# A change to a kernel

A Trainium2 kernel in raw Bass. Each change is traced through the code before it is run; then its result is given, and at the end why.

## The inputs

From the reference program:

~~~python
D_MODEL = 1024
BATCH = 1
SEQ = 1024
DEPTH = 1
DEC_BATCH = 1
DEC_SEQ = 32
PAST_LEN = 128
CHUNK = 64
HEAD_DIM = 64
CONV_DIM = 256
CONV_K = 3
FOX_HEADS = 8
FOX_DIM = FOX_HEADS * HEAD_DIM
MEM_HEADS = 4
MEM_DIM = MEM_HEADS * HEAD_DIM
N_MEM = 256
MIX_DIM = CONV_DIM + FOX_DIM + MEM_DIM
IN_COLS = 3 * CONV_DIM + 3 * FOX_DIM + FOX_HEADS + MEM_DIM
D_FF = 2816
Q_BLOCK = 128
EPS = 1e-6
F32 = jnp.float32
kernel_name = 'hybrid_streaming_conv_fox_memory_step'
_drawn_inputs = setup_inputs
def setup_inputs(seed: int = 0) -> dict:
    key = jax.random.key(seed)
    ks = jax.random.split(key, 32)
    def nrm(k, shape, scale=1.0):
        return jax.random.normal(k, shape, F32) * scale
    def gain(k, n):
        return 1.0 + 0.02 * jax.random.normal(k, (DEPTH, n), F32)
    return {
        'x_prompt': nrm(ks[0], (BATCH, SEQ, D_MODEL)),
        'x_sample': nrm(ks[1], (DEC_BATCH, DEC_SEQ, D_MODEL)),
        'cache_fox_k': nrm(ks[2], (DEPTH, DEC_BATCH, PAST_LEN, FOX_HEADS, HEAD_DIM)),
        'cache_fox_v': nrm(ks[3], (DEPTH, DEC_BATCH, PAST_LEN, FOX_HEADS, HEAD_DIM)),
        'cache_fox_logf': jax.nn.log_sigmoid(2.0 + nrm(ks[4], (DEPTH, DEC_BATCH, PAST_LEN, FOX_HEADS), 0.5)),
        'state_conv': nrm(ks[5], (DEPTH, DEC_BATCH, CONV_K - 1, CONV_DIM)),
        'cache_mem_k': nrm(ks[6], (DEPTH, DEC_BATCH, N_MEM, MEM_HEADS, HEAD_DIM)),
        'cache_mem_v': nrm(ks[7], (DEPTH, DEC_BATCH, N_MEM, MEM_HEADS, HEAD_DIM)),
        'mem_prompt': nrm(ks[8], (BATCH, N_MEM, D_MODEL)),
        'norm_ffn1': gain(ks[9], D_MODEL),
        'w_ffn1_gate': nrm(ks[10], (DEPTH, D_MODEL, D_FF), D_MODEL ** -0.5),
        'w_ffn1_up': nrm(ks[11], (DEPTH, D_MODEL, D_FF), D_MODEL ** -0.5),
        'w_ffn1_down': nrm(ks[12], (DEPTH, D_FF, D_MODEL), D_FF ** -0.5),
        'norm_mix': gain(ks[13], D_MODEL),
        'w_in': nrm(ks[14], (DEPTH, D_MODEL, IN_COLS), D_MODEL ** -0.5),
        'b_forget': 2.0 + nrm(ks[15], (DEPTH, FOX_HEADS), 0.5),
        'conv_w': nrm(ks[16], (DEPTH, CONV_K, CONV_DIM), CONV_K ** -0.5),
        'conv_b': nrm(ks[17], (DEPTH, CONV_DIM), 0.02),
        'q_norm_fox': gain(ks[18], HEAD_DIM),
        'k_norm_fox': gain(ks[19], HEAD_DIM),
        'q_norm_mem': gain(ks[20], HEAD_DIM),
        'k_norm_mem': gain(ks[21], HEAD_DIM),
        'norm_mem': gain(ks[22], D_MODEL),
        'w_mem_kv': nrm(ks[23], (DEPTH, D_MODEL, 2 * MEM_DIM), D_MODEL ** -0.5),
        'w_out': nrm(ks[24], (DEPTH, MIX_DIM, D_MODEL), MIX_DIM ** -0.5),
        'norm_ffn2': gain(ks[25], D_MODEL),
        'w_ffn2_gate': nrm(ks[26], (DEPTH, D_MODEL, D_FF), D_MODEL ** -0.5),
        'w_ffn2_up': nrm(ks[27], (DEPTH, D_MODEL, D_FF), D_MODEL ** -0.5),
        'w_ffn2_down': nrm(ks[28], (DEPTH, D_FF, D_MODEL), D_FF ** -0.5),
        'norm_final': gain(ks[29], D_MODEL),
    }
def setup_inputs(seed=0):
    import zlib
    import numpy as np
    out = dict(_drawn_inputs(seed))
    spreads = {}
    factors = {'cache_fox_logf': 33.176,
     'norm_ffn1': 4.687,
     'conv_b': 34.477,
     'q_norm_fox': 48.733,
     'k_norm_fox': 7.917,
     'q_norm_mem': 8.0,
     'k_norm_mem': 11.071,
     'norm_mem': 2.786,
     'norm_ffn2': 7.963,
     'norm_final': 8.569,
     'state_conv': 3.53}
    for name, (base, spread) in spreads.items():
        noise = np.random.default_rng([zlib.crc32(name.encode()), seed]).standard_normal(out[name].shape)
        drawn = base * np.exp(spread * noise) if base else spread * noise
        out[name] = __import__('jax').numpy.asarray(drawn.astype(out[name].dtype))
    for name, factor in factors.items():
        out[name] = (out[name] * factor).astype(out[name].dtype)
    return out
~~~

## The kernel

This version passes the check below. Parts that the changes do not touch are left out, as marked.

~~~python
import concourse.bass as bass
import concourse.mybir as mybir
from concourse.alu_op_type import AluOpType as ALU
from contextlib import ExitStack, nullcontext
F32 = mybir.dt.float32
F32R = mybir.dt.float32r
BF16 = mybir.dt.bfloat16
ACT = mybir.ActivationFunctionType
AX = mybir.AxisListType
P = 128
EPS = 1e-6
MASKED = -1e30
EXP_LN_SET = "natural_log_exp_and_others"
SILU_SET = "silu_and_others"
def hybrid_step(nc, i, o):
# ... lines 16 to 23 left out
    FH = i["b_forget"].shape[1]
    FOX = FH * HD
    MEM = i["w_mem_kv"].shape[2] // 2
    T = SEQ + DEC
    KT = D // P
    PAIR = P // HD
    CHUNKS = [(0, 384), (384, 384), (768, T - 768)]
# ... lines 31 to 33 left out
    PT = SEQ // P
    NF = DFF // (2 * P)
    HALF, QC = T // 2, T // 4
# ... lines 37 to 44 left out
    with ctx:
        def sb(name, shape, dt=F32, scope=ctx):
            return scope.enter_context(nc.sbuf_tensor(name, shape, dt))
        def sem(name):
            return ctx.enter_context(nc.semaphore(name))
        PS = ctx.enter_context(nc.psum_tensor("banks", [P, 8 * 512], F32))
        def bank(b, n, rows=P):
            return PS[0:rows, 512 * b:512 * b + n]
# ... lines 53 to 59 left out
        whi = sb("w_hi", [P, 4, KT * P], F32R)
        wlo = sb("w_lo", [P, 4, KT * P], F32R)
        ident = sb("ident", [P, P])
        onesD = sb("ones_over_d", [P, P])
# ... lines 64 to 75 left out
        g1 = ExitStack()
        HH1 = sb("hforms1_hi", [P, 7, 4, QC], F32R, g1)
        HL1 = sb("hforms1_lo", [P, 7, 4, QC], F32R, g1)
        HH0 = sb("hforms0_hi", [P, 7, 4, QC], F32R, g1)
        HL0 = sb("hforms0_lo", [P, 7, 4, QC], F32R, g1)
        HH, HL = (HH0, HH1), (HL0, HL1)
        FT = sb("hforms_f32", [P, 2, 8, QC], F32, g1)
        nr = sb("ffn_rstd", [P, T], F32, g1)
        xst = sb("x_again", [P, 2, HALF], F32, g1)
# ... lines 85 to 90 stand in the diff
        cw = sb("m1_m5", [P, QC], F32, g1)
        cu2 = sb("m1_m6", [P, QC], F32, g1)
        g1.close()
        ax = ExitStack()
        KS1 = sb("k_hi_twice", [P, PAIR, KEYS], F32R, ax)
        KS2 = sb("k_lo_and_one", [P, PAIR, KEYS], F32R, ax)
        VO = sb("v_and_ones", [P, NT + 1, PAIR, P], F32, ax)
        ktok = sb("k_by_token", [P, NT, P], F32, ax)
        ax.close()
        xT = sb("xT", [P, KT, T])
# ... lines 101 to 104 left out
        sq2 = sb("ffn_squares", [P, 2, KT, QC], F32, g2)
        sb("rest_of_forms1", [P, 14 * 4 * QC - KT * T - 2 * KT * QC], F32, g2)
        g3 = ExitStack()
        xtoka = sb("x_by_token_a", [P, 5, D], F32, g3)
        g3.close()
        aca = sb("acts_a", [P, 7, 2, 2, HALF], F32R, g2)
        astg = sb("acts_f32", [P, 4, 2, HALF], F32, g2)
        acb = sb("acts_b", [P, 4, 2, 2, HALF], F32R, g2)
        g2.close()
        ms_ = ExitStack()
# ... lines 115 to 120 stand in the diff
        sb("beside_norm", [P, T], F32, n1s)
        nsq = sb("norm_squares", [P, KT, CN], F32, n1s)
        nsum = sb("norm_sum", [P, CN], F32, n1s)
# ... lines 124 to 126 left out
        n1s.close()
# ... lines 128 to 153 left out
        fs.close()
        PRT = sb("probsT", [P, 4, 512], F32, xs)
        junk = sb("scores_minusF", [P, SEQ], F32, xs)
        nF = sb("minusF", [P, PAIR, KEYS], F32, xs)
# ... lines 158 to 163 stand in the diff
        memh = sb("memT_hi", [P, KT, NMEM], F32R, ems)
        meml = sb("memT_lo", [P, KT, NMEM], F32R, ems)
        ems.close()
        mst = sb("mix_again", [P, 3, T], F32, es)
        es.close()
        memf = [b[:, 0:4 * NMEM].rearrange("p (k n) -> p k n", k=4) for b in (mixf, vT)]
        memtok = [raw[:, 3, :], memtok1[:, :]]
        ms_.close()
# ... lines 172 to 183 left out
        FFN = semaphores("ffn", "gate_loaded up_loaded gate_sums up_sums gate_hi up_hi gate_lo up_lo gate_sums_lo "
# ... lines 185 to 187 left out
        FNORM = semaphores("ffn_norm", "squares sums mean rough dve")
        NORM = {1: semaphores("norm", "squares sums mean taken rough dve hi lo")}
        fg = semaphores("forget", "wloaded wsplit proj dve act past turned copied stored")
        W = semaphores("w_mixer", "loaded hi lo")
        CONVS = semaphores("conv", "proj stored state_loaded act dve")
        A = semaphores("att", "ck_loaded cv_loaded minusF_loaded proj squares sums rough nrm vcopied cturned past khi kdve "
                       "qhi qlo tturned tcopied scores smax mturned mcopied keyed expd pv rough_sum mixed stored")
        s_init = sem("attention_constants")
        MIX = semaphores("mix", "stored loaded0 loaded1 loaded2 hi lo")
        OUT = semaphores("w_out", "loaded0 loaded1 loaded2 loaded3 hi lo done resid")
# ... lines 198 to 203 left out
        ATTEND = MIXER[ITER["conv"]:]
        NG = len(ATTEND)
# ... lines 206 to 213 left out
        def split3(eng, out, w_hi, w_lo, x_hi, x_lo, first, last, added=False):
            eng.matmul(out, w_hi, x_hi, start=first, stop=False, skip_group_check=added)
            eng.matmul(out, w_hi, x_lo, start=False, stop=False, skip_group_check=added)
            return eng.matmul(out, w_lo, x_hi, start=False, stop=last, skip_group_check=added)
# ... lines 218 to 220 left out
        PBANK = {"fox": [0, 1, 2, 3, 4, 5, 0, 1, 7], "mem": [0, 1, 2, 3, 4]}
        NORMED = {k: [n for n, u in enumerate(PROJ[k]) if u[0] != "v"] for k in PROJ}
        SUMS_IN = {"fox": {n: n - 1 for n in range(1, 7)}, "mem": {n: n - 1 for n in range(1, 5)}}
# ... lines 224 to 257 left out
        def key_blocks(kind):
            r = []
            for j in range(PAIR):
                for e, c in FULL[kind]:
                    lo = max(P * e, 512 * c) if kind == "fox" else 512 * c
# ... lines 263 to 274 left out
        BLOCKS = {k: key_blocks(k) for k in ("fox", "mem")}
# ... lines 276 to 279 left out
        SBANK = [2, 3, 6]
# ... lines 281 to 304 left out
        MBANK = 0
        DVE_SUMS = [(0, 1), (0, 1), (1,)]
        def sums_before(n, c):
# ... lines 308 to 313 stand in the diff
        XG = [(0, 1, 2), (3, 4), (5, 6, 7, 8)]
        XBANK = [0, 2, 0, 2, 0, 2, 0, 2, 0]
        LEAD = 8
# ... lines 317 to 319 left out
        NU, NS = NF + LEAD, 2 * NF
        FORMS_AT = [4 * kk + 2 for kk in range(4)]
# ... lines 322 to 348 left out
        DBANK = [6, 7, 0, 1, 2, 3, 4, 5]
        FRUNS = [(0,), (1, 2), (3, 4), (5, 6), (7,), (8,)]
        FBANK = [6, 0, 2, 4]
        FRUN = {t: r for r, ts in enumerate(FRUNS) for t in ts}
        def f_acts(r):
            return sum(2 * len(ts) + 2 for ts in FRUNS[:r])
        def f_dves(r):
            return sum(4 + 2 * len(ts) for ts in FRUNS[:r])
# ... lines 357 to 362 stand in the diff
            return aca[:, z_p] if z_p < 7 else acb[:, z_p - 7]
        @block.sync
        def _(sp):
            def load_x(c):
                for t in XG[c]:
                    s, n = TILES[t]
                    src = xp[s:s + n, :] if t < PT else xsm[:, :]
                    sp.dma_start(x_tokens(t, n), src).then_inc(x0[f"loaded{c}"], 16)
# ... lines 371 to 480 left out
            def load_mixer(v):
                kind, it = MIXER[v]
                src = {"conv": [(w_in, U0), (w_in, C0), (w_in, B0)], "fox": [(w_in, Q0), (w_in, K0), (w_in, V0)],
# ... lines 484 to 625 left out
        def _(pool):
# ... lines 627 to 642 left out
            def ffn(n):
                f = FFN
                for g, (z, dh) in enumerate(GROUPS):
                    for p in range(NF):
                        e = 4 * NF * n + NF * g + p
                        pool.wait_ge(f["wd_hi"], e + 1)
                        pool.tensor_tensor(wlo[:, e % 4, :], raw[:, e % 4, :], whi[:, e % 4, :].bitcast(F32), ALU.subtract)\
                            .then_inc(f["wd_lo"], 1)
# ... lines 651 to 694 left out
            for v in range(ITER["conv"] + 1, len(MIXER)):
                if v == len(MIXER) - ITER["mem"] + 1:
                    for h in range(2):
                        pool.wait_ge(mp["hi"], h + 1)
                        ks = slice(4 * h, 4 * h + 4)
# ... lines 700 to 709 left out
        def _(act):
# ... lines 711 to 728 left out
            def rough(sem_, at, ms, r0):
                act.activation(r0, ms, ACT.Ln, bias=epsc[0:ms.shape[0], 0:1]).then_inc(sem_, 1)
                act.wait_ge(sem_, at + 1)
                act.activation(r0, r0, ACT.Exp, scale=-0.5).then_inc(sem_, 1)
            def first_rough(n):
                N, w = NORM[n], CHUNKS[0][1]
                act.wait_ge(N["mean"], 1)
                act.activation(nsum[:, 0:w], bank(DBANK[0], w), ACT.Copy).then_inc(N["taken"], 1)
                act.wait_ge(N["taken"], 1)
                rough(N["rough"], 0, nsum[:, 0:w], nr0[:, 0:w])
            def norm_rough(n, c):
                N, w = NORM[n], CHUNKS[c][1]
                act.wait_ge(N["mean"], c + 1)
                act.wait_ge(N["dve"], 11 * c)
                rough(N["rough"], 2 * c, bank(MBANK + c, w), nr0[:, 0:w])
            def norm_hi(n, c, ks):
                N = NORM[n]
                s, w = CHUNKS[c]
                for k in ks:
                    act.wait_ge(N["dve"], 11 * c + 3 + k + 1)
                    act.activation(hh[:, k, s:s + w], hf[:, k % 4, 0:w], ACT.Copy).then_inc(N["hi"], 1)
# ... lines 750 to 759 left out
            def part_hi(which, u, part):
                f = FFN
                G, before = (GSLOT, 0) if which == "gate" else (USLOT, 4)
                r = raw[:, :, :].rearrange("p a (h n) -> p (a h) n", n=4 * P)
# ... lines 764 to 770 stand in the diff
                    src = r[:, at:at + 1, :]
                if part < 2 and u % NU:
                    act.wait_ge(f[f"{which}_done"], 7 * LAST[u - 1] + q + n)
                elif part >= 2 and which == "gate" and u % NU:
                    act.wait_ge(f["up_done"], 7 * LAST[u - 1] + q + n)
                elif part >= 2 and which == "up":
                    act.wait_ge(f["gate_done"], 7 * LAST[u] + q + n)
                act.activation(slots(whi, wxh, G[q], n), src, ACT.Copy).then_inc(f[f"{which}_hi"], 1)
            def first_copy(which, s, b0):
# ... lines 780 to 784 left out
                act.activation(ca[:, :], bank(b0, QC), ACT.Copy).then_inc(f[f"{which}_m1"], 1)
            def silu_11(s, b0):
# ... lines 787 to 790 left out
                act.activation(gq[:, s % 2, 0, :], bank(b0, QC), ACT.Silu).then_inc(f["silu"], 1)
# ... lines 792 to 796 left out
            def forms_hi(n, z, kk):
                f = FFN
                m = 8 * n + 4 * z + kk
                act.wait_ge(f["forms"], 6 * m + 6)
# ... lines 801 to 817 stand in the diff
                act.wait_ge(f[f"act_loaded{m % 4}"], 16 * (m // 4) + 16)
                if z:
                    act.wait_ge(f["down_done"], 4 * NF * n + NF + p + 1)
                elif p == 0:
                    act.wait_ge(f["up_done"], 7 * (NS * n + NS - LEAD))
                elif p == 7:
                    act.wait_ge(f["stored"], 16 * (NS * n + NS))
                act.activation(acts(p)[:, 0, :, :], astg[:, m % 4, :, :], ACT.Copy).then_inc(f["act_hi"], 1)
            def wd_hi(n, g, p):
# ... lines 827 to 835 left out
                act.activation(whi[:, e % 4, :], raw[:, e % 4, :], ACT.Copy).then_inc(f["wd_hi"], 1)
            def ffn(n, ready, weights_free, more_free):
# ... lines 838 to 856 stand in the diff
                more_free()
                part_hi("gate", u0, 4)
                half_rough(n, 2)
                half_rough(n, 3)
                nc.scalar.preload_act_table_set(SILU_SET)
                gate_before = None
                for w, (which, u, s, z, b0, first, last) in enumerate(PRODUCTS[n]):
# ... lines 864 to 943 left out
            def mix_hi(b):
                if b < KT - 1:
                    act.wait_ge(MIX[f"loaded{b % 3}"], 16 * (b // 3) + 16)
                    src = mst[:, b % 3, :]
                else:
                    act.wait_ge(A["mixed"], 18 * NG)
                    src = mixf[:, :]
                act.activation(hh[:, b, :], src, ACT.Copy).then_inc(MIX["hi"], 1)
            def attend(g):
# ... lines 953 to 979 left out
                def tokens(q):
# ... lines 981 to 983 left out
                    src = PS[0:n, 512 * b + at:512 * b + at + nt * P].rearrange("p (t n) -> p t n", t=nt)
# ... lines 985 to 987 left out
                    for j in range(PAIR):
                        mm = act.activation(VO[0:n, t0:t0 + nt, j, half_rows(j)], src[:, :, half_rows(j)], ACT.Copy)
# ... lines 990 to 1002 left out
                def exps(n):
# ... lines 1004 to 1008 left out
                    src = bank(SBANK[n % 3], w, kr)
# ... lines 1010 to 1072 left out
                done = 0
# ... lines 1074 to 1092 left out
            for g in range(NG):
                if ATTEND[g] == ("mem", 0):
                    act.wait_ge(mp["loaded"], 32)
                    for t in range(2):
                        if t:
                            act.wait_ge(mp["act"], t)
                        act.activation(memsq[:, :], memtok[t], ACT.Square, accum_out=tiny[:, t:t + 1]).then_inc(mp["act"], 1)
                    act.wait_ge(mp["dve"], 1)
                    rough(mp["act"], 2, tiny[:, 2:4], tiny[:, 14:16])
                attend(g)
# ... lines 1103 to 1109 stand in the diff
                    n = TILES[t][1]
                    act.wait_ge(fin["turned"], 2 * t + 2)
                    if r > 1 and x == 0:
# ... lines 1113 to 1122 left out
        def _(dve):
# ... lines 1124 to 1129 left out
            def rstd(sem_, at, ms, r0, r):
                dve.scalar_tensor_tensor(r, ms, EPS, r0, ALU.add, ALU.mult).then_inc(sem_, 1)
                dve.wait_ge(sem_, at + 1)
                dve.scalar_tensor_tensor(r, r, -0.5, r0, ALU.mult, ALU.mult).then_inc(sem_, 1)
                dve.wait_ge(sem_, at + 2)
                dve.scalar_tensor_tensor(r, r, 1.5, r0, ALU.add, ALU.mult).then_inc(sem_, 1)
                dve.wait_ge(sem_, at + 3)
            def chunk_sums(n, c):
# ... lines 1138 to 1144 left out
                dve.wait_ge(N["sums"], 3 * c + 2)
                if c:
                    dve.wait_ge(N["mean"], c)
                    dve.wait_ge(N["dve"], 3)
                dve.tensor_tensor(nsum[:, 0:w], nsq[:, 0, 0:w], nsq[:, 1, 0:w], ALU.add).then_inc(N["sums"], 1)
            def norm_rstd(n, c):
                N, w = NORM[n], CHUNKS[c][1]
                dve.wait_ge(N["rough"], 2 * c + 2)
# ... lines 1153 to 1156 left out
            def norm_chunk(n, c):
# ... lines 1158 to 1161 left out
                def lo(k):
                    dve.wait_ge(N["hi"], KT * c + k + 1)
                    dve.tensor_tensor(hl[:, k, s:s + w], hf[:, k % 4, 0:w], hh[:, k, s:s + w].bitcast(F32),
                                      ALU.subtract).then_inc(N["lo"], 1)
                for k in range(KT):
                    if KT * c + k >= 4:
                        dve.wait_ge(N["lo"], KT * c + k - 3)
                    dve.scalar_tensor_tensor(hf[:, k % 4, 0:w], xT[:, k, s:s + w], gain[:, n, k:k + 1],
                                             nrm[:, 0:w], ALU.mult, ALU.mult).then_inc(N["dve"], 1)
                    if k >= 2:
                        lo(k - 2)
# ... lines 1173 to 1179 stand in the diff
                S = f[f"{which}_sums"]
                other, j = ("up", u - 1) if which == "gate" else ("gate", u)
                if part == 0:
# ... lines 1183 to 1186 left out
                    dve.tensor_tensor(SS[:, 1, :], A21, A22, ALU.add).then_inc(S, 1)
                    dve.tensor_tensor(SS[:, 2, :], A11, A21, ALU.subtract).then_inc(S, 1)
                else:
                    dve.wait_ge(S, 4 * u + 1)
                    dve.tensor_tensor(SS[:, 0, :], SS[:, 1, :], A11, ALU.subtract).then_inc(S, 1)
# ... lines 1192 to 1198 stand in the diff
                at = quad + (0 if which == "gate" else 4)
                dve.wait_ge(f[f"{which}_hi"], 5 * u + (1, 3, 5)[part])
# ... lines 1201 to 1207 stand in the diff
                dve.tensor_tensor(slots(wlo, wxl, slot, 2), SS[:, 2 * part:2 * part + 2, :],
                                  slots(whi, wxh, slot, 2).bitcast(F32), ALU.subtract)\
                   .then_inc(f[f"{which}_sums_lo"], 1)
            def combine(which, s, b0, step):
                f = FFN
                C, D = f[f"{which}_c"], f[f"{which}_done"]
                X, Y, Z = (bank(b0 + b, QC) for b in range(3))
                out = gq[:, s % 2] if which == "gate" else actf
                if step == 0:
                    dve.wait_ge(f[f"{which}_m1"], s + 1)
                    dve.wait_ge(D, 7 * s + 2)
                    dve.tensor_tensor(cu2[:, :], ca[:, :], Y, ALU.add).then_inc(C, 1)
                elif step == 1:
                    dve.wait_ge(D, 7 * s + 3)
                    dve.tensor_tensor(cw[:, :], ca[:, :], Z, ALU.add).then_inc(C, 1)
                elif step == 2:
# ... lines 1224 to 1229 left out
                    dve.tensor_tensor(out[:, 3, :], cw[:, :], Y, ALU.add).then_inc(C, 1)
                elif step == 3:
                    dve.wait_ge(D, 7 * s + 6)
                    dve.wait_ge(C, 5 * s + 1)
                    dve.tensor_tensor(out[:, 1, :], cu2[:, :], Z, ALU.add).then_inc(C, 1)
                else:
                    dve.wait_ge(D, 7 * s + 7)
                    dve.tensor_tensor(out[:, 2, :], ca[:, :], Y, ALU.add).then_inc(C, 1)
            def multiply(s, b0, q):
                f = FFN
                if q == 0:
# ... lines 1241 to 1244 left out
                    dve.tensor_tensor(actf[:, 0, :], gq[:, s % 2, 0, :], bank(b0, QC), ALU.mult).then_inc(f["prod"], 1)
                    return
                dve.wait_ge(f["silu"], 4 * s + 4)
                dve.wait_ge(f["up_c"], 5 * s + {3: 3, 1: 4, 2: 5}[q])
# ... lines 1249 to 1256 stand in the diff
                dve.tensor_tensor(q[:, 0:2, :], q[:, 0:2, :], q[:, 2:4, :], ALU.add).then_inc(N["sums"], 1)
                dve.wait_ge(N["sums"], at + 2)
                dve.tensor_tensor(q[:, 4, :], q[:, 0, :], q[:, 1, :], ALU.add).then_inc(N["sums"], 1)
            def half_rstd(n, c):
                N = FNORM
                s = QC * c
# ... lines 1263 to 1269 stand in the diff
                s = HALF * z
                q = FT[:, m % 2]
                if a == 0:
# ... lines 1273 to 1275 left out
                    dve.wait_ge(FNORM["dve"], 12 * n + 6 * z + 6)
                    if z:
                        dve.wait_ge(f["again"], 16 * (4 * n + kk + 1))
                first, last = ((0, 7), (3, 5))[a]
                k = kk + 4 * a
# ... lines 1281 to 1287 stand in the diff
                F, at = FFN["forms"], 6 * m
                q = FT[:, m % 2]
                if part == 0:
# ... lines 1291 to 1298 left out
            def forms(n, z, kk):
                forms_normed(n, z, kk, 0)
                forms_normed(n, z, kk, 1)
                forms_sums(n, z, kk, 0)
                forms_sums(n, z, kk, 1)
            def forms_lo(n, z, kk, qs=(0, 7)):
                f = FFN
                m = 8 * n + 4 * z + kk
                dve.wait_ge(f["forms_hi"], m + 1)
                r = slice(*qs)
# ... lines 1309 to 1316 stand in the diff
                forms_lo(n, 0, 1)
                forms(n, 0, 3)
# ... lines 1319 to 1326 left out
            def add_down(n, g):
# ... lines 1328 to 1331 left out
                for e in range(8):
                    d, c = 4 * dh + e // 2, e % 2
                    s = HALF * z + QC * c
# ... lines 1335 to 1338 left out
                    dve.scalar_tensor_tensor(xT[:, d, s:s + QC], bank(DBANK[e], QC), 0.5, xT[:, d, s:s + QC],
                                             ALU.mult, ALU.add).then_inc(f["resid"], 1)
# ... lines 1341 to 1355 stand in the diff
                    if first:
                        part_lo(which, u, 1)
                        sums_lo(which, u, 1)
                        part_lo(which, u, 2)
                    combine(which, s, b0, 0)
                    combine(which, s, b0, 1)
                    if nxt and first:
                        sums(*nxt, 0)
# ... lines 1364 to 1482 left out
            def mix_lo(b):
                src = mst[:, b % 3, :] if b < KT - 1 else mixf[:, :]
                dve.wait_ge(MIX["hi"], b + 1)
                dve.tensor_tensor(hl[:, b, :], src, hh[:, b, :].bitcast(F32), ALU.subtract).then_inc(MIX["lo"], 1)
            def attend(g):
# ... lines 1488 to 1538 left out
                def mixed(x):
# ... lines 1540 to 1544 left out
                    dve.tensor_tensor(lt[l, 0:w], PS[l, b:b + w], lr[l, 0:w], ALU.mult).then_inc(A["mixed"], 1)
# ... lines 1546 to 1555 left out
                for m in range(NSQ[kind]):
# ... lines 1557 to 1560 left out
                    if kind == "mem" and it == 0 and m == 0:
                        dve.wait_ge(MIX["stored"], 16 * (ITER["conv"] + g))
# ... lines 1563 to 1579 left out
            for g in range(NG):
                if ATTEND[g] == ("mem", 0):
# ... lines 1582 to 1584 left out
                    rstd(mp["dve"], 1, tiny[:, 2:4], tiny[:, 14:16], tiny[:, 12:14])
                    for t in range(2):
                        dve.tensor_scalar(memtok[t], memtok[t], tiny[:, 12 + t:13 + t], None, ALU.mult)\
                           .then_inc(mp["scaled"], 1)
                attend(g)
# ... lines 1590 to 1601 stand in the diff
                at = f_dves(r)
                k = len(tiles)
                dve.wait_ge(fin["act"], f_acts(r) + 2 * k)
                if r:
                    dve.wait_ge(fin["dve"], at)
                dve.tensor_tensor(f_cols(r, 4), f_cols(r, 0), f_cols(r, 2), ALU.add).then_inc(fin["dve"], 1)
# ... lines 1608 to 1619 left out
        def _(pe):
            pe.wait_ge(s_const, 12)
            def x_turn(t):
# ... lines 1623 to 1628 left out
                for k in range(KT):
                    b = 512 * (XBANK[t] + k // 4) + P * (k % 4)
                    mm = pe.transpose(PS[:, b:b + n], x_tokens(t, n)[:, k * P:(k + 1) * P], ident[0:n, 0:n])
                    if k % 4 == 3:
                        mm.then_inc(x0["turned"], 1)
            def norm_mean(n, c):
                w = CHUNKS[c][1]
                if c not in DVE_SUMS[n]:
                    pe.wait_ge(NORM[n]["squares"], c + 1)
                    for k in range(KT):
                        mm = pe.matmul(bank(MBANK + c, w), onesD[:, :], nsq[:, k, 0:w], start=k == 0,
                                       stop=k == KT - 1)
                    mm.then_inc(NORM[n]["mean"], 1)
                    return
                pe.wait_ge(NORM[n]["sums"], sums_before(n, c) + 3)
                pe.matmul(bank(MBANK + c, w), onesD[:, :], nsum[:, 0:w], start=True, stop=True).then_inc(NORM[n]["mean"], 1)
            def product(b, block, x_hi, x_lo, s, w, fresh=None, steps=range(KT), between=lambda: None):
                for k in steps:
                    if k == SUMS_AT:
                        between()
                    if fresh:
                        n, c = fresh
                        pe.wait_ge(NORM[n]["lo"], KT * c + k + 1)
                    ks = slice(k * P, (k + 1) * P)
                    mm = split3(pe, bank(b, w), whi[:, block, ks], wlo[:, block, ks], x_hi[:, k, s:s + w],
                                x_lo[:, k, s:s + w], k == 0, k == KT - 1)
# ... lines 1655 to 1669 stand in the diff
                old = earlier(which, s)
                def ready(q):
                    if q in (0, 3, 6):
                        pe.wait_ge(f[f"{which}_lo"], 3 * u + 1 + q // 3)
                    elif q in (1, 4):
                        pe.wait_ge(f[f"{which}_sums_lo"], 2 * u + 1 + q // 4)
                    if old and q == 0:
                        pe.wait_ge(f["silu" if old[0] == "gate" else "prod"], 4 * old[2] + 1)
# ... lines 1678 to 1683 left out
                def part(q, kk):
                    w_hi, w_lo = slots(whi, wxh, G[q], 1), slots(wlo, wxl, G[q], 1)
                    pe.wait_ge(f["forms_lo"], 8 * n + 4 * z + kk + 1)
                    ks = slice(kk * P, (kk + 1) * P)
                    mm = split3(pe, bank(b0 + CHAIN[q], QC), w_hi[:, 0, ks], w_lo[:, 0, ks], HH[z][:, q, kk, :],
                                HL[z][:, q, kk, :], q < 3 and kk == 0, kk == 3, q >= 3)
                    if kk == 3:
                        mm.then_inc(D, 1)
# ... lines 1692 to 1703 left out
            def down_group(n, g):
# ... lines 1705 to 1713 left out
                for p in range(NF):
# ... lines 1715 to 1719 left out
                    for j in range(2):
                        first, last = p == 0 and j == 0, p == NF - 1 and j == 1
                        for x in (1, 2, 3, 4, 5, 6, 7, 0) if first and mean_first else range(8):
# ... lines 1723 to 1736 left out
                            mm = split3(pe, bank(DBANK[x], QC), whi[:, e % 4, ws], wlo[:, e % 4, ws],
# ... lines 1738 to 1741 left out
            def ffn(n):
                for w, (which, u, s, z, b0, first, last) in enumerate(PRODUCTS[n]):
                    pair_product(n, which, u, s, z, b0, w == 0)
                for g in range(4):
                    down_group(n, g)
# ... lines 1747 to 1755 left out
            def forget_gates():
                pe.wait_ge(fg["wsplit"], 6)
                for c, (s, w) in enumerate(CHUNKS):
                    consumed(ITER["conv"] - 1, c + 1)
                    for k in range(KT):
                        mm = split3(pe, bank(5 + c, w), wfh[:, k, :], wfl[:, k, :], hh[:, k, s:s + w],
# ... lines 1762 to 1792 left out
            def turn_memory():
                pe.wait_ge(mp["scaled"], 2)
                for k in range(KT):
                    for t in range(2):
                        b = 512 * TOK_BANK[k // 2] + NMEM * (k % 2) + t * P
                        mm = pe.transpose(PS[:, b:b + P], memtok[t][:, k * P:(k + 1) * P], ident[:, :])
                    if k % 2:
                        mm.then_inc(mp["turned"], 1)
            def attend(g):
# ... lines 1802 to 1858 left out
                def scores(n):
# ... lines 1860 to 1875 left out
                    for c in range(0, w, 512):
# ... lines 1877 to 1880 left out
                        if diag:
                            mm = pe.matmul(PS[0:rows, base + w - rows:base + w], identb[0:rows, 0:rows],
# ... lines 1883 to 1892 left out
                def turn_four(j, h):
# ... lines 1894 to 1905 left out
                    for t in range(4):
                        mm = turn_max(2 + PT * j + 4 * h + t, (2, 3, 7, 7)[2 * j + h], t * P)
                    mm.then_inc(A["mturned"], 1)
                def keyed(n):
                    j, kc, kr, vo, q0, w, ob, oc, first, last, diag = BLOCKS[kind][n]
# ... lines 1911 to 1920 left out
                    mm = pe.matmul(dst, KS2[:, j, kc:kc + kr], Q2[:, j, q0:q0 + w], start=False, stop=not diag)
                    if diag:
                        mm = pe.matmul(PS[0:kr, at:at + kr], maskb[0:kr, 0:kr], identb[0:kr, 0:kr], start=False, stop=True)
# ... lines 1924 to 1926 left out
                def last_v(steps):
                    s, w = span(kind, 8)
                    for k in steps:
                        if k == 0:
                            pe.wait_ge(A["smax"], 18 * g + 9)
                        mm = product(PBANK[kind][8], w_slot(v, 2), hh, hl, s, w, None, (k,))
                        if k == KT - 1:
                            mm.then_inc(A["proj"], 1)
                def weigh(n):
                    j, kc, kr, vo, q0, w, ob, oc, first, last, diag = BLOCKS[kind][n]
# ... lines 1937 to 1947 left out
                for n, (what, b, c) in enumerate(PROJ[kind]):
# ... lines 1949 to 1958 left out
                    sums = (lambda m=SUMS_IN[kind][n]: head_sums(m)) if n in SUMS_IN[kind] else (lambda: None)
# ... lines 1960 to 1998 left out
                for n in range(NB[kind] + 2):
# ... lines 2000 to 2011 left out
                    for h in range(2):
                        if n == TURN2[kind][h]:
# ... lines 2014 to 2038 stand in the diff
                pe.wait_ge(FFN["resid"], 58 + 2 * t if t < 4 else 64)
                if t >= 4:
                    pe.wait_ge(fin["dve"], f_dves(FRUN[t - 4]) + 4 + 2 * (t - 4 - FRUNS[FRUN[t - 4]][0]) + 2)
                for k in range(KT):
                    b = 512 * (FBANK[t % 4] + k // 4) + P * (k % 4)
                    mm = pe.transpose(PS[0:n, b:b + P], xT[:, k, s:s + n], ident[:, :])
                    if k % 4 == 3:
                        mm.then_inc(fin["turned"], 1)
# ... lines 2047 to 2072 left out
~~~

## The check

Each version is built for the chip and then run in the instruction-level simulator with its race detector on. The run must end, and the outputs must be finite and agree with the reference within bounds. A version can fail by a data race, a semaphore race, a deadlock, NaN or inf, wrong values, a read of memory that it has not written, or a refusal by the build. The simulator fills memory that was never written with NaN and refuses most reads of bytes that still belong to an earlier tile. The race detector takes semaphore waits and drains, with what follows from them, as order. Queue order serves between TensorE's matmuls and transposes, except in the row-tile case below; on another engine it does not order a compute instruction's write after an earlier compute instruction's read, whatever the distance. It also counts as data races, when nothing orders them, two engines on one PSUM bank and 32-partition quadrant, reads included; two matmuls from different row tiles of one tiling mode into one bank and quadrant; and two Pool instructions in which different Q7 cores both read or both write the same 16 partitions, the cores being counted from each operand's start partition. A wait on an engine's compute instruction covers its earlier compute instructions. Most reads of SBUF or PSUM bytes last written under another tensor's name are refused, padding included.

## Change 1, to the kernel above

~~~diff
--- before.py
+++ after.py
@@ -85,6 +85,11 @@
         SS = sb("w_sums", [P, 4, 4 * P], F32, g1)
         wxh = sb("w_more_hi", [P, 2, 4 * P], F32R, g1)
         wxl = sb("w_more_lo", [P, 2, 4 * P], F32R, g1)
+        ge = ExitStack()
+        sb("beside_first_sums", [P, 64], F32, ge)
+        SSE = sb("first_w_sums", [P, 4, 4 * P], F32, ge)
+        nre = sb("first_rstd", [P, HALF], F32, ge)
+        ge.close()
         gq = sb("silu_gate", [P, 2, 4, QC], F32, g1)
         actf = sb("act_f32", [P, 4, QC], F32, g1)
         ca = sb("m1", [P, QC], F32, g1)
@@ -115,6 +120,9 @@
         hh = sb("h_hi", [P, KT, T], F32R, ms_)
         hl = sb("h_lo", [P, KT, T], F32R, ms_)
         mixf = sb("mix_f32", [P, T], F32, ms_)
+        sqs = ExitStack()
+        sqe = sb("first_squares", [P, 2, KT, QC], F32, sqs)
+        sqs.close()
         vT = sb("vT", [P, T], F32, ms_)
         qT = sb("qT", [P, T], F32, ms_)
         n1s = ExitStack()
@@ -158,6 +166,7 @@
         xs.close()
         es = ExitStack()
         sb("beside_sums", [P, 2 * 512 + HD + 20], F32, es)
+        sb("beside_forms", [P, 140], F32, es)
         woh = sb("w_out_hi", [P, 4, D], F32R, es)
         wol = sb("w_out_lo", [P, 4, D], F32R, es)
         ems = ExitStack()
@@ -308,6 +317,8 @@
             return 3 * sum(x < c for x in DVE_SUMS[n])
         TOK_BANK = [3, 4, 5, 7]
         OBANK = [0, 1, 2, 3, 4, 5, 6, 7]
+        def out_bank(c, d):
+            return OBANK[d % 4 if c == 2 else d]
         GSLOT = [0, 1, 2, 3, 4, 5, 6]
         USLOT = [7, 8, 9, 3, 4, 5, 6]
         CHAIN = [0, 1, 2, 0, 1, 2, 1]
@@ -357,6 +368,12 @@
         def f_cols(r, first):
             c = 8 * (r % 2) + first
             return tiny[:, c:c + len(FRUNS[r])]
+        def squares_of(n, c):
+            return (sqe if n else FT)[:, c] if c < 2 else sq2[:, c - 2]
+        def rstd_of(n, s, w):
+            return nre[:, s:s + w] if n and s + w <= HALF else nr[:, s:s + w]
+        def sums_of(which, u):
+            return SSE if which == "gate" and u == NU else SS
         def x_tokens(t, n):
             return xtoka[0:n, t, :] if t < 5 else xtokb[0:n, t - 5, :]
         def acts(z_p):
@@ -764,7 +781,7 @@
                 q, n = ((0, 1), (1, 2), (3, 1), (4, 2), (6, 1))[part]
                 if part in (1, 3):
                     act.wait_ge(f[f"{which}_sums"], 4 * u + (3 if part == 1 else 4))
-                    src = SS[:, 0:2, :] if part == 1 else SS[:, 2:4, :]
+                    src = sums_of(which, u)[:, 0:2, :] if part == 1 else sums_of(which, u)[:, 2:4, :]
                 else:
                     act.wait_ge(f[f"{which}_loaded"], 32 * u + 32)
                     at = before + {0: 0, 2: 1, 4: 3}[part]
@@ -801,17 +818,17 @@
                 if z:
                     act.wait_ge(f["spilled0"], 16 * n + 16)
                     act.wait_ge(f["spilled1"], 16 * n + 16)
+                elif n and kk == 0:
+                    act.wait_ge(OUT["done"], 3 * KT)
                 act.activation(HH[z][:, :, kk, :], FT[:, m % 2, 0:7, :], ACT.Copy).then_inc(f["forms_hi"], 1)
-            def squares_of(c):
-                return FT[:, c] if c < 2 else sq2[:, c - 2]
             def half_squares(n, c, ready):
                 ready(c)
                 s = QC * c
-                act.activation(squares_of(c), xT[:, :, s:s + QC], ACT.Square).then_inc(FNORM["squares"], 1)
+                act.activation(squares_of(n, c), xT[:, :, s:s + QC], ACT.Square).then_inc(FNORM["squares"], 1)
             def half_rough(n, c):
                 N = FNORM
                 act.wait_ge(N["mean"], 4 * n + c + 1)
-                rough(N["rough"], 8 * n + 2 * c, bank(4 + c, QC), squares_of(c)[:, 5, :])
+                rough(N["rough"], 8 * n + 2 * c, bank(4 + c, QC), squares_of(n, c)[:, 5, :])
             def act_hi(n, z, p):
                 f = FFN
                 m = 2 * NF * n + NF * z + p
@@ -838,19 +855,27 @@
                 f, u0 = FFN, NU * n
                 half_squares(n, 0, ready)
                 half_squares(n, 1, ready)
+                if n:
+                    half_rough(n, 0)
+                    half_rough(n, 1)
                 weights_free()
                 part_hi("gate", u0, 0)
                 part_hi("gate", u0, 1)
-                half_rough(n, 0)
-                half_rough(n, 1)
-                part_hi("gate", u0, 2)
-                part_hi("gate", u0, 3)
+                if n == 0:
+                    half_rough(n, 0)
+                    half_rough(n, 1)
+                    part_hi("gate", u0, 2)
+                    part_hi("gate", u0, 3)
                 if n == 0:
                     for t in XG[2]:
                         x_copy(t)
                 forms_hi(n, 0, 0)
+                if n:
+                    part_hi("gate", u0, 2)
                 half_squares(n, 2, ready)
                 forms_hi(n, 0, 1)
+                if n:
+                    part_hi("gate", u0, 3)
                 half_squares(n, 3, ready)
                 forms_hi(n, 0, 2)
                 forms_hi(n, 0, 3)
@@ -1103,7 +1128,8 @@
             for b in range(4, KT):
                 mix_hi(b)
                 w_out_hi(b)
-            ffn(1, lambda c: act.wait_ge(OUT["resid"], 24), lambda: None, lambda: None)
+            ffn(1, lambda c: act.wait_ge(OUT["resid"], 2 * KT if c < 2 else 3 * KT),
+                lambda: act.wait_ge(OUT["done"], 2 * KT + 5), lambda: None)
             nc.scalar.preload_act_table_set(EXP_LN_SET)
             for r, tiles in enumerate(FRUNS):
                 for x, t in enumerate(tiles):
@@ -1173,7 +1199,7 @@
                 lo(KT - 2)
                 lo(KT - 1)
             def sums(which, u, part):
-                f = FFN
+                f, SS = FFN, sums_of(which, u)
                 r = raw[:, :, :].rearrange("p a (h n) -> p (a h) n", n=4 * P)
                 at = 0 if which == "gate" else 4
                 A11, A12, A21, A22 = (r[:, at + q, :] for q in range(4))
@@ -1192,7 +1218,7 @@
                     dve.wait_ge(S, 4 * u + 3)
                     dve.tensor_tensor(SS[:, 3, :], A12, SS[:, 0, :], ALU.subtract).then_inc(S, 1)
             def part_lo(which, u, part):
-                f = FFN
+                f, SS = FFN, sums_of(which, u)
                 quad, q = ((0, 0), (1, 3), (3, 6))[part]
                 slot = (GSLOT if which == "gate" else USLOT)[q]
                 r = raw[:, :, :].rearrange("p a (h n) -> p (a h) n", n=4 * P)
@@ -1201,7 +1227,7 @@
                 dve.tensor_tensor(slots(wlo, wxl, slot, 1), r[:, at:at + 1, :],
                                    slots(whi, wxh, slot, 1).bitcast(F32), ALU.subtract).then_inc(f[f"{which}_lo"], 1)
             def sums_lo(which, u, part):
-                f = FFN
+                f, SS = FFN, sums_of(which, u)
                 slot = (GSLOT if which == "gate" else USLOT)[1 + 3 * part]
                 dve.wait_ge(f[f"{which}_hi"], 5 * u + 2 + 2 * part)
                 dve.wait_ge(f[f"{which}_sums"], 4 * u + 4)
@@ -1249,8 +1275,8 @@
                 dve.tensor_tensor(actf[:, q, :], actf[:, q, :], gq[:, s % 2, q, :], ALU.mult).then_inc(f["prod"], 1)
             def half_sums(n, c):
                 N = FNORM
-                q = FT[:, c]
-                at = 3 * (n + c)
+                q = squares_of(n, c)
+                at = 3 * (2 * n + c)
                 dve.wait_ge(N["squares"], 4 * n + c + 1)
                 dve.tensor_tensor(q[:, 0:4, :], q[:, 0:4, :], q[:, 4:8, :], ALU.add).then_inc(N["sums"], 1)
                 dve.wait_ge(N["sums"], at + 1)
@@ -1263,7 +1289,7 @@
                 dve.wait_ge(N["rough"], 8 * n + 2 * c + 2)
                 if c:
                     dve.wait_ge(N["dve"], 12 * n + 3 * c)
-                rstd(N["dve"], 12 * n + 3 * c, bank(4 + c, QC), (FT[:, c] if c < 2 else sq2[:, c - 2])[:, 5, :], nr[:, s:s + QC])
+                rstd(N["dve"], 12 * n + 3 * c, bank(4 + c, QC), squares_of(n, c)[:, 5, :], rstd_of(n, s, QC))
             def forms_normed(n, z, kk, a):
                 f = FFN
                 m = 8 * n + 4 * z + kk
@@ -1281,7 +1307,7 @@
                 x = xst[:, a, :] if z else xT[:, k, 0:HALF]
                 dve.scalar_tensor_tensor(q[:, first:last + 1:last - first, :], x.rearrange("p (h n) -> p h n", h=2),
                                          gain[:, 2 * n, k:k + 1],
-                                         nr[:, s:s + HALF].rearrange("p (h n) -> p h n", h=2),
+                                         rstd_of(n, s, HALF).rearrange("p (h n) -> p h n", h=2),
                                          ALU.mult, ALU.mult).then_inc(f["forms"], 1)
             def forms_sums(n, z, kk, part):
                 m = 8 * n + 4 * z + kk
@@ -1309,8 +1335,16 @@
                 lo = dve.tensor_tensor(HL[z][:, r, kk, :], FT[:, m % 2, r, :], HH[z][:, r, kk, :].bitcast(F32), ALU.subtract)
                 if qs[1] == 7:
                     lo.then_inc(f["forms_lo"], 1)
+            def out_resid(m0, m1):
+                for m in range(m0, m1):
+                    c, d = divmod(m, KT)
+                    s, w = CHUNKS[c]
+                    dve.wait_ge(OUT["done"], m + 1)
+                    dve.tensor_tensor(xT[:, d, s:s + w], xT[:, d, s:s + w], bank(out_bank(c, d), w), ALU.add)\
+                       .then_inc(OUT["resid"], 1)
             def four_forms(n):
-                forms(n, 0, 0)
+                if n == 0:
+                    forms(n, 0, 0)
                 forms(n, 0, 1)
                 forms_lo(n, 0, 0)
                 forms(n, 0, 2)
@@ -1341,15 +1375,26 @@
             def ffn(n, ready):
                 f, u0 = FFN, NU * n
                 ready()
+                if n:
+                    half_sums(n, 0)
+                    half_sums(n, 1)
                 sums("gate", u0, 0)
                 sums("gate", u0, 1)
                 if n == 0:
-                    half_sums(0, 0)
-                half_sums(n, 1)
-                part_lo("gate", u0, 0)
-                sums_lo("gate", u0, 0)
+                    half_sums(n, 0)
+                    half_sums(n, 1)
+                    part_lo("gate", u0, 0)
+                    sums_lo("gate", u0, 0)
+                else:
+                    out_resid(2 * KT, 2 * KT + 4)
                 half_rstd(n, 0)
                 half_rstd(n, 1)
+                if n:
+                    forms(n, 0, 0)
+                    out_resid(2 * KT + 4, 2 * KT + 5)
+                    part_lo("gate", u0, 0)
+                    sums_lo("gate", u0, 0)
+                    out_resid(2 * KT + 5, 3 * KT)
                 four_forms(n)
                 for w, (which, u, s, z, b0, first, last) in enumerate(PRODUCTS[n]):
                     nxt = next_run(which, u)
@@ -1590,12 +1635,7 @@
             for b in range(4, KT):
                 mix_lo(b)
             dve.wait_ge(s_xback, 16)
-            for m in range(3 * KT):
-                c, d = divmod(m, KT)
-                s, w = CHUNKS[c]
-                dve.wait_ge(OUT["done"], m + 1)
-                dve.tensor_tensor(xT[:, d, s:s + w], xT[:, d, s:s + w], bank(OBANK[d], w), ALU.add)\
-                   .then_inc(OUT["resid"], 1)
+            out_resid(0, 2 * KT)
             ffn(1, lambda: None)
             dve.wait_ge(fin["gain"], 16)
             for r, tiles in enumerate(FRUNS):
@@ -1655,15 +1695,16 @@
                 return mm
             def half_mean(n, c):
                 N = FNORM
-                q = FT[:, c] if c < 2 else sq2[:, c - 2]
+                q = squares_of(n, c)
                 pe.wait_ge(N["squares"], 4 * n + c + 1)
                 for k in range(KT):
                     mm = pe.matmul(bank(4 + c, QC), onesD[:, :], q[:, k, :], start=k == 0, stop=k == KT - 1)
                 mm.then_inc(N["mean"], 1)
             def half_mean_of_sum(n, c):
                 N = FNORM
-                pe.wait_ge(N["sums"], 3 * (n + c) + 3)
-                pe.matmul(bank(4 + c, QC), onesD[:, :], FT[:, c, 4, :], start=True, stop=True).then_inc(N["mean"], 1)
+                pe.wait_ge(N["sums"], 3 * (2 * n + c) + 3)
+                pe.matmul(bank(4 + c, QC), onesD[:, :], squares_of(n, c)[:, 4, :], start=True, stop=True)\
+                  .then_inc(N["mean"], 1)
             def pair_product(n, which, u, s, z, b0, by_block):
                 f = FFN
                 G, D, C = GSLOT if which == "gate" else USLOT, f[f"{which}_done"], f[f"{which}_c"]
@@ -2014,25 +2055,36 @@
                             turn_four(1, h)
             for g in range(NG):
                 attend(g)
-            for c, (s, w) in enumerate(CHUNKS):
+            def out_product(c, d, ks):
+                s, w = CHUNKS[c]
+                if ks[0] == 0 and c == 1:
+                    pe.wait_ge(OUT["resid"], d + 1)
+                elif ks[0] == 0 and c == 2:
+                    pe.wait_ge(OUT["resid"], KT * (1 + d // 4) + d % 4 + 1)
+                elif ks[0] == 0 and OBANK[d] not in SBANK:
+                    pe.wait_ge(A["mixed"], 18 * (NG - 1) + {0: 12, 1: 6, 4: 15, 5: 18, 7: 9}[OBANK[d]])
+                for k in ks:
+                    if c == 0:
+                        pe.wait_ge(OUT["lo"], k + 1)
+                        pe.wait_ge(MIX["lo"], k + 1)
+                    h, l = (whi, wlo) if k < 4 else (woh, wol)
+                    ds = slice(d * P, (d + 1) * P)
+                    mm = split3(pe, bank(out_bank(c, d), w), h[:, k % 4, ds], l[:, k % 4, ds], hh[:, k, s:s + w],
+                                hl[:, k, s:s + w], k == 0, k == KT - 1)
+                if ks[-1] == KT - 1:
+                    mm.then_inc(OUT["done"], 1)
+            for c in range(2):
                 for ks in ((0, 1, 2, 3), (4, 5, 6), (7,)):
                     for d in range(KT):
-                        if ks[0] == 0 and c:
-                            pe.wait_ge(OUT["resid"], KT * (c - 1) + d + 1)
-                        elif ks[0] == 0 and OBANK[d] not in SBANK:
-                            pe.wait_ge(A["mixed"], 18 * (NG - 1) + {0: 12, 1: 6, 4: 15, 5: 18, 7: 9}[OBANK[d]])
-                        for k in ks:
-                            if c == 0:
-                                pe.wait_ge(OUT["lo"], k + 1)
-                                pe.wait_ge(MIX["lo"], k + 1)
-                            h, l = (whi, wlo) if k < 4 else (woh, wol)
-                            ds = slice(d * P, (d + 1) * P)
-                            mm = split3(pe, bank(OBANK[d], w), h[:, k % 4, ds], l[:, k % 4, ds], hh[:, k, s:s + w],
-                                        hl[:, k, s:s + w], k == 0, k == KT - 1)
-                        if ks[0] == 7:
-                            mm.then_inc(OUT["done"], 1)
-            half_mean(1, 0)
-            half_mean_of_sum(1, 1)
+                        out_product(c, d, ks)
+            for first in (0, 4):
+                for ks in ((0, 1, 2, 3), (4, 5, 6, 7)):
+                    for d in range(first, first + 4):
+                        out_product(2, d, ks)
+                if first == 0:
+                    for c in range(2):
+                        half_mean_of_sum(1, c)
+            pe.wait_ge(OUT["resid"], 3 * KT)
             ffn(1)
             for t in range(NT):
                 s, n = TILES[t]
~~~

### Trace

**Step 1, the hunks.**
- SBUF: `SSE` and `nre` go under `gq`/`actf`; `sqe` goes under `vT`, `qT` and what follows; `beside_forms`, of 560 B, moves `woh`/`wol` and the tensors after them.
- `out_bank` maps chunk 2 to banks 0..3. `squares_of`, `rstd_of` and `sums_of` select the new tensors.
- ACT: `part_hi` sources, a new `OUT["done"]` wait in `forms_hi`, a new order in `ffn(1)`, `ready` at 16 or 24, `weights_free` at 21.
- DVE: `sums`, `part_lo`, `sums_lo` use `sums_of`; `half_sums` counts from 3*(2n+c); `out_resid` is split around norm work; `forms(1,0,0)` moves.
- PE: means read `squares_of`; `out_product` splits chunk 2 in two halves with the means between; a wait for resid 24 follows.

**Step 2, addresses.** T=1056, HALF=528, QC=264, KT=8, NF=11, NU=19. Offsets are counted from the start of g1, which is taken to be the start of `xT` (the size of `rest_of_forms1` supports this). `HH0` is 59136..88704, `HL0` ..118272, `FT` ..135168 (slot 0 ends at 126720), `nr` ..139392, `xst` ..143616, `SS` ..151808, `wxh` ..155904, `wxl` ..160000. `gq` is 160000..168448 and `actf` ..172672. `SSE` is 160256..168448 and `nre` 168448..170560, so they lie exactly inside `gq` and the front of `actf`. `xT` is 0..33792, `hh` ..67584, `hl` ..101376, `mixf` ..105600, `sqe` 105600..122496. The base of `woh` depends on left-out lines 128 to 153.

**Step 3, sqe.** Could ACT overwrite live attention data? `half_squares(1,0)` waits for resid 16. DVE gives that after OUT done 16, which PE gives after attention and after `MIX["lo"]` 8. The printed engine reads of `vT`/`qT` are therefore behind it. Stores from left-out lines cannot be examined. The data read, `xT` columns 0..528, is in chunks 0 and 1, final at resid 16; DVE's concurrent chunk 2 writes start at column 768. `sqe` starts past `hl` and `mixf`, so PE's chunk 2 operands stay intact.

**Step 4, counts of FNORM.** Pass 0 makes sums 0..6. Pass 1 has at=6 and 9; `half_mean_of_sum` waits for 9 and 12. Squares are 5 and 6, means 5 and 6, and roughs reach 10 and 12 against `8*n+2*c+2` = 10, 12. DVE goes 12..15..18, and `forms_normed` waits for 12+6=18. These agree.

**Step 5, the mean banks.** PE writes banks 4 and 5 between the halves. DVE's last reads there are chunk 1, d=4 and 5. `half_sums` follows `out_resid(0,16)` on DVE, and the wait for sums covers those earlier reads. Chunk 2 no longer uses bank 4 or 5, so ACT's rough and DVE's rstd meet no matmul there. For chunk 2 to skip 4..7 the resid side must agree: it reads `bank(out_bank(c, d), w)`, the same map.

**Step 6, banks 0..3.** For d=0, PE waits for resid 8*1+0+1=9, chunk 1 d=0. For d=3 it waits for 12. For d=4 the wait is 8*2+0+1=17, the chunk 2 d=0 read; for d=7 it is 20. Done rises 17..20 in d order, then 21..24. Every start is behind the right drain, and only one group is open per bank.

**Step 7, whi and wlo.** Does `part_hi("gate",19,0)` overwrite w_out under PE? Gate slots 0..6 cover k=0..3 of `whi`. Done 21 is d=4's k=7 matmul, issued after the group (0,1,2,3) for all of d=4..7. The TensorE page says matmuls start and complete in program order, so done 21 follows the last `whi`/`wlo` read. ACT waits for 21; DVE's `part_lo` follows `out_resid(20,21)`, which waits for 21 too. Slots 8 and 9, `wxh`/`wxl`, belong to up only, later.

**Step 8, SSE.** It is written before chunk 2 ends. `mst` may lie there; its readers are covered because done 16 required MIX lo 8, which required hi 8. `wol` must end at or below 160256, so `woh` must start at or below 127488. Is `SSE` dead before `gq` is written? `SSE[:,0]` (160256..162304) and `SSE[:,1]` are read by hi part 1 and lo part 0. The PE products behind silu need `gate_sums_lo`. Combine step 2 onward comes after the q=4 and q=5 operands were ready, with `sums_lo(...,1)` earlier in the loop. `gq[:,1]` is first written for the next s. The ordering runs through PE, so it does not lean on DVE queue order. `sums_of` serves all readers: `part_hi`, `sums`, `sums_lo`.

**Step 9, nre.** `rstd_of(1,0,264)` and (1,264,264) write `nre`; `rstd_of(1,0,528)` reads all of it. c=2 gives 792>528, so `nr`, and z=1 reads `nr[528:]`. The `actf` writes wait for up products that need forms_lo, hence come after every `nre` read.

**Step 10, forms under the product.** `forms(1,0,0)`, m=8, writes FT slot 0, 118272..126720, perhaps while PE reads `woh`. It is safe only if `woh` starts at or past 126720; `beside_forms` looks sized for that, but the base is left out. `sqe[:,1]` entries 4..7 share FT slot 0: their readers (sum, mean, rough, rstd) end behind DVE 18. `HH0` overlaps `hh`/`hl`, and the new wait for done 24 holds ACT; `HL0` is written after forms_hi. FT slot 1 follows `out_resid` to 24. `sq2` lies over `hh`, but c=2 waits for resid 24. DVE's read of `xT` after its own writes is ordered through ACT's resid 16 wait and rough.

**Step 11, a cycle?** Squares (16), sums, then done 17..20, means, roughs. DVE takes resid 17..20 before rstd; PE needs only sums 12 for the means. Then PE d=4..7, done 21, ACT parts 0 and 1 (gate_sums 79 is already given), DVE lo parts, resid 24, ACT squares 2. ACT's `forms_hi` waits for done 24, and PE needs resid 20 at most for that. No cycle shows. SP's wait before `gate_loaded` is left out; if it needed resid 24, DVE would stop at `sums`.

**Step 12, space.** With `woh` at 126720, `meml` ends at 126720+32768+16384=175872, 32 B beyond the end of g1. The absolute total cannot be formed, since fixed tensors are left out.

**Step 13, weighing.** No printed line gives a fault. The riskiest access is the early split into w_out's slots; `act.wait_ge(OUT["done"], 2 * KT + 5)` closes it with PE order. What remains is the unseen base of `woh`, SP's waits and the space. The forecast is a pass; a data race on `woh` would be the next candidate.

Verdict before the run: it passes the check (chance of passing: 80 in 100).

### Result

The version passed the check. It also gave the right result on a Trainium2 chip.

## Why change 1 passed

A near version failed with a data race:

~~~text
RaceCondition: Single-core race (core 0)
WRITE(silu_gate) without proper synchronization with prior op WRITE(first_w_sums) which is DVE instruction #1511, but this WRITE is only synchronized with DVE instructions through #1504.
Prior Instruction I-8436 : DVE TensorTensor wait:S[ffn_up_sums]>=77 out=[dt.float32@first_w_sums_set:[[2048, 128], [1, 512]]] in=[dt.float32@first_w_sums_set+512:[[2048, 128], [1, 512]], dt.float32@w_raw_set+2048:[[4096, 128], [1, 512]]] op=AluOpType.subtract  update:S[ffn_up_sums]++1
[cut]
~~~

From that version to this one:

~~~diff
--- before.py
+++ after.py
@@ -373,6 +373,6 @@
         def rstd_of(n, s, w):
             return nre[:, s:s + w] if n and s + w <= HALF else nr[:, s:s + w]
-        def sums_of(u):
-            return SSE if u == NU else SS
+        def sums_of(which, u):
+            return SSE if which == "gate" and u == NU else SS
         def x_tokens(t, n):
             return xtoka[0:n, t, :] if t < 5 else xtokb[0:n, t - 5, :]
@@ -782,5 +782,5 @@
                 if part in (1, 3):
                     act.wait_ge(f[f"{which}_sums"], 4 * u + (3 if part == 1 else 4))
-                    src = sums_of(u)[:, 0:2, :] if part == 1 else sums_of(u)[:, 2:4, :]
+                    src = sums_of(which, u)[:, 0:2, :] if part == 1 else sums_of(which, u)[:, 2:4, :]
                 else:
                     act.wait_ge(f[f"{which}_loaded"], 32 * u + 32)
@@ -1200,5 +1200,5 @@
                 lo(KT - 1)
             def sums(which, u, part):
-                f, SS = FFN, sums_of(u)
+                f, SS = FFN, sums_of(which, u)
                 r = raw[:, :, :].rearrange("p a (h n) -> p (a h) n", n=4 * P)
                 at = 0 if which == "gate" else 4
@@ -1219,5 +1219,5 @@
                     dve.tensor_tensor(SS[:, 3, :], A12, SS[:, 0, :], ALU.subtract).then_inc(S, 1)
             def part_lo(which, u, part):
-                f, SS = FFN, sums_of(u)
+                f, SS = FFN, sums_of(which, u)
                 quad, q = ((0, 0), (1, 3), (3, 6))[part]
                 slot = (GSLOT if which == "gate" else USLOT)[q]
@@ -1228,5 +1228,5 @@
                                    slots(whi, wxh, slot, 1).bitcast(F32), ALU.subtract).then_inc(f[f"{which}_lo"], 1)
             def sums_lo(which, u, part):
-                f, SS = FFN, sums_of(u)
+                f, SS = FFN, sums_of(which, u)
                 slot = (GSLOT if which == "gate" else USLOT)[1 + 3 * part]
                 dve.wait_ge(f[f"{which}_hi"], 5 * u + 2 + 2 * part)
~~~

The easiest place to break is `SSE`, which lies under `gq` and lives only briefly. `return SSE if which == "gate" and u == NU else SS` keeps the sums for up unit 19 in `SS`. The near version had `return SSE if u == NU else SS`.

Its message names a DVE subtract waiting for `ffn_up_sums` >= 77, which is 4*19+1. It writes `first_w_sums` at offset 0 and reads raw at +2048, which is 4 times 512. That is `sums("up", 19, 1)`, the line `SS[:, 0, :]` = `SS[:, 1, :]` minus `A11`. A `silu_gate` write was ordered only through DVE #1504, while this write is #1511. The message does not name the instruction writing `silu_gate`; likely it is the Silu copy or a gate `combine`.

The gate sums are safe because of a chain: `sums_lo` raises `gate_sums_lo`, PE waits for it before q 1 and 4, and `combine` waits on `gate_done`. The up sums have no such link to the gate output. The rule comes from the check and the message: a compute instruction's write on bytes shared with an earlier compute instruction needs the order of a wait or an explicit drain, under any names, pairs of TensorE's matmuls and transposes apart. On a chip, overlap could corrupt the up weights' sums or the gate; not run.

The trace in hindsight. The forecast was right. Step 8 decided it: it found `SSE` under `gq` and the order through `gate_sums_lo` and PE. It never tested the up sums of unit 19, nor the `which == "gate"` guard, which the near version shows to be essential, so the real risk is only partly closed. The recount agrees: `SSE` 160256..168448, done 21, FNORM 9 and 12, and DVE 18. Steps 2, 8 and 10 rest on an assumed base for `xT` or an unseen base for `woh`; step 8 also on left-out `silu` and `combine` waits; steps 3 and 11 leave DMA waits open. The pass settles for the checker the doubts about `woh`'s base, SP's waits and space.

To carry over. When an early buffer is laid under a later tensor and chosen by an index that two streams share, check each stream separately for a path of waits or drains from its last access of the shared bytes to the later tensor's first write of those bytes; a path for the gate stream says nothing of the up stream.
